# A change to a kernel

A Trainium2 kernel in Tile. Each change is traced through the code before it is run; then its result is given, and at the end why.

## The inputs

From the reference program:

~~~python
D_MODEL = 1024
BATCH = 1
SEQ = 512
DEPTH = 2
N_META = 16
N_A_LAYERS = DEPTH // 2
N_B_LAYERS = DEPTH - N_A_LAYERS
NORM_EPS = 1e-6
GDN_QK_HEADS = 8
GDN_V_HEADS = 16
GDN_DK = 128
GDN_DV = 128
GDN_CONV = 4
GDN_CHUNK = 64
GDN_QK_W = GDN_QK_HEADS * GDN_DK
GDN_V_W = GDN_V_HEADS * GDN_DV
GDN_CONV_W = 2 * GDN_QK_W + GDN_V_W
GDN_IN_W = GDN_CONV_W + GDN_V_W + 2 * GDN_V_HEADS
MLA_HEADS = 16
MLA_NOPE = 128
MLA_ROPE = 64
MLA_V = 128
MLA_Q_RANK = 256
MLA_KV_RANK = 128
MLA_QK = MLA_NOPE + MLA_ROPE
MLA_V_W = MLA_HEADS * MLA_V
MLA_IN_W = MLA_Q_RANK + MLA_V_W
ROPE_THETA = 10000.0
Q_BLOCK = 128
DEPTH_2 = 1
CTX_LEN = 256
GRID_W = 64
EPS = 1e-6
MIX_WIDTH = D_MODEL
GLA_WIDTH = MIX_WIDTH // 2
DIFF_WIDTH = MIX_WIDTH - GLA_WIDTH
GLA_HEADS = 4
GLA_DV = GLA_WIDTH // GLA_HEADS
GLA_DK = GLA_DV // 2
GLA_QK = GLA_HEADS * GLA_DK
GLA_GATE_RANK = 16
GLA_GATE_NORM = 16.0
GLA_CHUNK = 64
DIFF_HEADS = 4
DIFF_DV = DIFF_WIDTH // DIFF_HEADS
DIFF_DH = DIFF_DV // 2
def setup_inputs(seed=0):
    out = dict(first_inputs(seed))
    for name, value in second_inputs(seed + 1).items():
        if name != "x":
            out[name + "_2"] = value
    return out
def setup_inputs(seed=0):
    import zlib
    import numpy as np
    out = dict(_drawn_inputs(seed))
    spreads = {}
    factors = {'post_norm': 2.68,
     'gdn_out_norm': 2.867,
     'kv_norm': 4.585,
     'kv_latent_norm': 3.91,
     'mla_q_latent_norm': 8.0,
     'ctx_2': 2.813,
     'b_mod_2': 7.285,
     'norm1_g_2': 8.0,
     'gla_gate_up_2': 3.482,
     'gla_gate_bias_2': 8.0,
     'gla_norm_g_2': 8.0,
     'diff_q_norm_g_2': 8.0,
     'diff_k_norm_g_2': 8.0,
     'diff_lambda_q_2': 64.0,
     'diff_lambda_k_2': 8.0,
     'diff_norm_g_2': 64.0,
     'norm2_g_2': 8.0}
    for name, (base, spread) in spreads.items():
        noise = np.random.default_rng([zlib.crc32(name.encode()), seed]).standard_normal(out[name].shape)
        drawn = base * np.exp(spread * noise) if base else spread * noise
        out[name] = __import__('jax').numpy.asarray(drawn.astype(out[name].dtype))
    for name, factor in factors.items():
        out[name] = (out[name] * factor).astype(out[name].dtype)
    return out
~~~

## The kernel

This version passes the check below. Parts that the changes do not touch are left out, as marked.

~~~python
import math
import numpy as np
import concourse.bass as bass
import concourse.tile as tile
from concourse import mybir
F32 = mybir.dt.float32
F32R = mybir.dt.float32r
BF16 = mybir.dt.bfloat16
AF = mybir.ActivationFunctionType
ALU = mybir.AluOpType
AX = mybir.AxisListType
PSUM = bass.MemoryType.PSUM
DRAM = bass.MemoryType.DRAM
T = 528
# ... lines 15 to 19 left out
def _units(w, kt, mt):
    K, M = w.shape
# ... lines 22 to 27 left out
VEC = {}
def _layout(inp):
# ... lines 30 to 32 left out
    def add(name, a, vs=vecs):
        VEC[name] = (sum(v.shape[1] for v in vs), a.shape[1], vs is vecs2)
        vs.append(a)
# ... lines 36 to 53 left out
    cw = inp["gdn_conv_w"][0].reshape(4, 32, 128)
    add("conv", np.ascontiguousarray(cw.transpose(2, 1, 0).reshape(128, 128)))
# ... lines 56 to 96 left out
    out["wmo"] = np.ascontiguousarray(mo.reshape(16, 128, 1024))
    ctx = inp["ctx_2"][0]
    out["ctxT"] = np.ascontiguousarray(ctx.T.reshape(8, 128, 256).transpose(1, 0, 2).reshape(128, 2048))
# ... lines 100 to 126 left out
    for h in (64, 32, 16, 8, 4, 2, 1):
        same = (i[:, None] // (2 * h)) == (i[None, :] // (2 * h))
        lv.append((same & ((i[:, None] // h) != (i[None, :] // h))).astype(f))
# ... lines 130 to 136 left out
class K:
    def __init__(self, tc, ins, outs, dbg):
        self.tc, self.nc, self.ins, self.outs, self.dbg = tc, tc.nc, ins, outs, dbg
        self.n, self.nt = 0, NT
    def uid(self, s):
        self.n += 1
        return f"{s}{self.n}"
    def setup(self, es):
        tc, nc = self.tc, self.nc
        self.cp = es.enter_context(tc.tile_pool(name="cp", bufs=1))
        self.wp = es.enter_context(tc.tile_pool(name="wp", bufs=1))
# ... lines 148 to 151 left out
        mk = self.wp.tile([128, 1024], F32, tag="raw", name="mk", bufs=2)
        nc.scalar.dma_start(mk[:, 0:256], self.ins["consts"][:, 384:640])
        maskf, maskq = mk[:, 0:128], mk[:, 128:256]
        nv = self.ins["vecs"].shape[1]
# ... lines 156 to 170 left out
    def close_psum(self):
        self.pes.close()
    def v(self, name, i=0, n=1):
        o, _, second = VEC[name]
# ... lines 175 to 179 left out
    def psf(self):
        return self.pc.tile([128, 512], F32, tag="f", name=self.uid("pf"), bufs=2)
    def weights(self, src, lo_eng=None, pool=None, n=2):
        nc = self.nc
        F = src.shape[1]
        raw = self.wp.tile([128, F], F32, tag="raw", name=self.uid("raw"), bufs=2)
        pool = pool or self.wp
        nc.sync.dma_start(raw, src)
        hi = pool.tile([128, F], F32R, tag="whi", name=self.uid("whi"), bufs=n)
        lo = pool.tile([128, F], F32R, tag="wlo", name=self.uid("wlo"), bufs=n)
        for o in range(0, F, 512):
            c = slice(o, min(o + 512, F))
            nc.scalar.activation(hi[:, c], raw[:, c], AF.Copy)
            (lo_eng or nc.gpsimd).tensor_tensor(lo[:, c], raw[:, c], hi[:, c].bitcast(F32), op=ALU.subtract)
        return hi, lo
    def split(self, hi, lo, src, lo_eng=None):
        nc = self.nc
        nc.scalar.activation(hi, src, AF.Copy)
        (lo_eng or nc.vector).tensor_tensor(lo, src, hi.bitcast(F32), op=ALU.subtract)
# ... lines 199 to 205 left out
    def rsqrt(self, out, s, mul, add, shape_n):
        nc = self.nc
        p = s.shape[0]
# ... lines 209 to 211 left out
    def tok_bcast(self, sq, width, wins, parts, bank):
        nc = self.nc
        pt = bank()
# ... lines 215 to 219 left out
        out = [bank()[:, 0:n] for _, n in parts]
# ... lines 221 to 226 left out
def gdn(k, es, Gp):
    tc, nc = k.tc, k.nc
    ins = k.ins
    pool = lambda name, **kw: es.enter_context(tc.tile_pool(name=name, bufs=1, **kw))
    pp, pm, px = (pool(n, space=PSUM) for n in ("pp", "pm", "px"))
    bank = lambda p, n: p.tile([128, 512], F32, tag="b", name=k.uid("b"), bufs=n)
    pP, pM, pX = (lambda: bank(pp, 2)), (lambda: bank(pm, 3)), (lambda: bank(px, 3))
# ... lines 234 to 246 left out
    with tc.tile_pool(name="x0", bufs=1) as xp:
# ... lines 248 to 268 left out
    def step(n):
        for g_ in bg[:]:
            for _ in range(n):
# ... lines 272 to 279 left out
    def proj(src, evac, M=128):
        todo = pend[:]
        pend.clear()
        hi, lo = k.weights(src)
# ... lines 284 to 353 left out
    def conv_silu(src, ti):
        xc = xcs[nconv[0] % 2]
        nconv[0] += 1
        proj(src, lambda o, n, ps: nc.scalar.activation(xc[:, 3 + o:3 + o + n], ps, AF.Copy))
# ... lines 358 to 378 left out
    BT = ((0, 8), (8, 16))
    D = [k.dr.tile([4, 4 * (e - a), 1024], F32, name=f"D{a}") for a, e in BT]
# ... lines 381 to 385 left out
    def qk_head(g, pA):
        for s in range(2):
# ... lines 388 to 395 left out
            pend.append(lambda s=s, tk=tk, tk0=tk0, psm=psm: qk_back(g, s, tk, tk0, psm))
        pend.append(lambda: grams(g, pA))
# ... lines 398 to 405 left out
    def grams(g, pA):
        K_, Q_ = Kt[g], Qt[g]
        pgs = []
        for B in (K_, Q_):
# ... lines 410 to 413 left out
            pgs.append(pg)
# ... lines 415 to 444 left out
    def inv_batch(bt):
        h0, h1 = BT[bt]
        n = 16 * (h1 - h0)
        Ms = [G("lan")[:n, 0:512].rearrange("p (j i) -> p j i", j=16) for _ in range(2)]
        src = D[bt].rearrange("b h f -> (b h) f")
        for a in range(2):
            nc.sync.dma_start(Ms[a].rearrange("p j i -> p (j i)"), src[:, 512 * a:512 * a + 512])
        nc.sync.dma_start(D0[bt][0].rearrange("h (j i) -> j h i", j=16), Gm[:, h0:h1, 0])
        M0 = wk.tile([8, 16, 16], F32, tag="l0", name=k.uid("lan0"), bufs=2)[:h1 - h0]
        nc.sync.dma_start(M0.rearrange("p j i -> p (j i)"), D0[bt][0])
        Tt = wk.tile([128, 32, 32], F32, tag="t4k", name=k.uid("lanT"), bufs=1)[:n]
        T0 = wk.tile([8, 16, 16], F32, tag="l0", name=k.uid("lanT0"), bufs=2)[:h1 - h0]
# ... lines 457 to 463 left out
        def meta():
            yield from subst(lambda j: M0[:, j], T0, h1 - h0, 16, nc.vector)
            nc.sync.dma_start(D0[bt][1], T0.rearrange("p j i -> p (j i)"))
            nc.sync.dma_start(Gm[:, h0:h1, 0], D0[bt][1].rearrange("h (j i) -> j h i", j=16))
# ... lines 468 to 470 left out
    def pair_T(g):
# ... lines 472 to 479 left out
        for hh_ in range(2):
# ... lines 481 to 489 left out
            st.append((h, tdh, udh, Np, U1))
# ... lines 491 to 507 left out
        for h in (2 * g, 2 * g + 1):
# ... lines 509 to 512 left out
            kds.append((h, kd, kd0))
# ... lines 514 to 528 left out
    def scan(g):
        vt, vt0 = Vt.pop(g)
# ... lines 531 to 563 left out
        for i in range(2):
            h = 2 * g + i
            tk, tk0 = norms(G1[h][:, 16:T], o0[:, i], 1.0 / 128, EPS, "ro")
            pend.append(lambda h=h, tk=tk, tk0=tk0: onorm_back(h, tk, tk0))
# ... lines 568 to 574 left out
    def v_pair(g):
        vt = []
        vt0 = wk.tile([16, 2, 128], F32, tag="vt0", name=k.uid("vt0"), bufs=3)
        for i in range(2):
# ... lines 579 to 587 left out
            vt.append(t)
        Vt[g] = vt, vt0
    Y = {}
# ... lines 591 to 594 left out
    def z_split(h):
        Y[h] = [Gp.tile([128, T], F32R, tag="G", name=f"Y{h}_{i}", bufs=NG) for i in range(2)]
# ... lines 597 to 622 left out
        z_head(h)
    v_pair(4)
    step(99)
    pair_T(4)
    for g in range(4, 8):
        if g < 7:
            pair_T(g + 1)
        scan(g)
        if g < 7:
            v_pair(g + 1)
        for h in range(3 * g - 8, 3 * g - 5):
            z_head(h)
        for h in range(4 * g - 16, min(4 * g - 12, 13)):
            z_split(h)
    for h in range(13, 16):
        z_split(h)
    return [Y[h] for h in range(16)]
def gdn_out(k, Y, h1, bgw):
    tc, nc, ins = k.tc, k.nc, k.ins
    with tc.tile_pool(name="go", bufs=1, reuse_waits="tile") as gop:
        wk = k.wk = gop
        o2 = gop.tile([128, 8, T], F32, name="o2")
        sq = gop.tile([128, T], F32, name="osq")
        two = lambda ap: ap.rearrange("p (a b) -> p a b", a=2)
        for m in range(8):
            ps = k.ps2()
            for half in range(2):
                hi, lo = k.weights(ins["wgo"][2 * m + half])
                for i in range(8):
                    h = 8 * half + i
                    Gh, Gl = Y[h]
                    k.mm3([ps[:, 0, 0:264], ps[:, 1, 0:264]], (hi[:, 128 * i:128 * i + 128], lo[:, 128 * i:128 * i + 128]),
                          [(Gh[:, o:o + 264], Gl[:, o:o + 264]) for o in (0, 264)], h == 0, h == 15)
            pv = ps[:, :, 0:264]
            nc.scalar.activation(two(o2[:, m]), pv, AF.Copy)
            if m == 0:
                nc.scalar.activation(two(sq), pv, AF.Square)
            else:
                s = wk.tile([128, T], F32, tag="t", name=k.uid("w"), bufs=3)
                nc.scalar.activation(two(s), pv, AF.Square)
                nc.vector.tensor_tensor(sq, sq, s, op=ALU.add)
            bgw()
        xs = []
        xd = ins["xT"].rearrange("p (k t) -> p k t", k=8)
        for i in range(8):
            x = wk.tile([128, T], F32, tag="x", name=k.uid("x"), bufs=3)
            nc.sync.dma_start(x, xd[:, i])
            xs.append(x)
        rb = k.tok_bcast(sq, 1024, CH, H2, k.ps1)
        for i in range(8):
            s = wk.tile([128, T], F32, tag="t", name=k.uid("w"), bufs=3)
# ... lines 674 to 680 stand in the diff
    two = lambda ap: ap.rearrange("p (a b) -> p a b", a=2)
    e2 = ExitStack()
    ga = es.enter_context(tc.tile_pool(name="ga", bufs=1, side="right", reuse_waits="tile"))
    at = e2.enter_context(tc.tile_pool(name="at", bufs=1, side="right", reuse_waits="tile"))
    ropet = at.tile([128, 2, T], F32, name="ropet")
    nc.scalar.dma_start(ropet.rearrange("p a t -> p (a t)"), ins["rope"])
    k.rope_t = ropet
    ckv = [at.tile([128, T], F32R, name=f"ckv{i}") for i in range(2)]
    cq = [at.tile([128, 2, 512], F32R, name=f"cq{i}") for i in range(2)]
    KR = [at.tile([128, T], F32R, name=f"KR{i}") for i in range(2)]
    gq = at.tile([128, 2], F32, name="gq")
    nc.vector.tensor_scalar(gq, k.v("ql", 0, 2), 192.0 ** -0.5, None, op0=ALU.mult)
    with tc.tile_pool(name="hn1", bufs=1, reuse_waits="tile") as hp:
        k.wk = hp
        def tmp(n=T, dt=F32, nm="t"):
            return hp.tile([128, n], dt, tag="t", name=k.uid(nm), bufs=4)
        hh = hp.tile([128, 8, 512], F32R, name="mh")
        hl = hp.tile([128, 8, 512], F32R, name="ml")
        sq = hp.tile([128, T], F32, name="msq")
        wkd = []
        for j in range(2):
            w = k.wp.tile([128, 1024], F32, tag="raw", name=f"wkd{j}", bufs=2)
            nc.sync.dma_start(w, ins["wkd"][j])
            wkd.append(w)
        wq = [k.weights(ins["wmi"][m]) for m in range(2)]
        pk = [k.ps2() for _ in range(2)]
        pq = [k.ps1() for _ in range(2)]
        for i in range(8):
            a = hp.tile([128, T], F32, tag="a", name=k.uid("a"), bufs=2)
            nc.scalar.activation(a, h1[:, i], AF.Copy, scale=k.v("kvn", i))
            g = k.v("pre1", i)
            nc.scalar.activation(hh[:, i], h1[:, i, 16:T], AF.Copy, scale=g)
            nc.vector.scalar_tensor_tensor(hl[:, i], h1[:, i, 16:T], g, hh[:, i].bitcast(F32), op0=ALU.mult, op1=ALU.subtract)
            if i == 0:
                nc.scalar.activation(sq, h1[:, i], AF.Square)
            else:
                s = tmp()
                nc.scalar.activation(s, h1[:, i], AF.Square)
                (nc.gpsimd if i < 6 else nc.vector).tensor_tensor(sq, sq, s, op=ALU.add)
            for j in range(2):
                for b, (o, n) in enumerate(H2):
                    nc.tensor.matmul(pk[j][:, b, 0:n], wkd[j][:, 128 * i:128 * i + 128], a[:, o:o + n], start=i == 0, stop=i == 7)
            for m in range(2):
                k.mm3([pq[m]], tuple(x[:, 128 * i:128 * i + 128] for x in wq[m]), [(hh[:, i], hl[:, i])], i == 0, i == 7)
        rb = k.tok_bcast(sq, 1024, CH, H2, k.psf)
        rs = hp.tile([128, T], F32, name="rs1")
        for a, (o, n) in enumerate(H2):
            nc.scalar.activation(rs[:, o:o + n], rb[a], AF.Copy)
        cc, kr, sqc = tmp(), tmp(), tmp()
        nc.vector.tensor_tensor(two(cc), pk[0][:, :, 0:264], two(rs), op=ALU.mult)
        nc.vector.tensor_tensor(two(kr), pk[1][:, :, 0:264], two(rs), op=ALU.mult)
        nc.scalar.activation(sqc, cc, AF.Square)
        rb = k.tok_bcast(sqc, 128, CH, H2, k.psf)
        for a, (o, n) in enumerate(H2):
            nc.vector.scalar_tensor_tensor(cc[:, o:o + n], cc[:, o:o + n], k.v("kvl"), rb[a], op0=ALU.mult, op1=ALU.mult)
        k.split(ckv[0], ckv[1], cc)
        rope(k, kr, KR, 0, T, lambda s: tmp(s[1]))
        cqf = [tmp(512) for _ in range(2)]
        sq2 = [tmp(512) for _ in range(2)]
        for m in range(2):
            nc.vector.tensor_tensor(cqf[m], pq[m], rs[:, 16:T], op=ALU.mult)
            nc.scalar.activation(sq2[m], cqf[m], AF.Square)
        nc.vector.tensor_tensor(sq2[0], sq2[0], sq2[1], op=ALU.add)
        rb, = k.tok_bcast(sq2[0], 256, [(128 * c, 128) for c in range(4)], [(0, 512)], k.psf)
        for m in range(2):
            nc.vector.scalar_tensor_tensor(cqf[m], cqf[m], gq[:, m:m + 1], rb, op0=ALU.mult, op1=ALU.mult)
# ... lines 747 to 752 stand in the diff
                k.mm3([ps], tuple(x[:, 128 * i:128 * i + 128] for x in w), [(hh[:, i], hl[:, i])], i == 0, i == 7)
            sz = ga.tile([128, 512], F32, name=f"sz{h}")
            nc.vector.tensor_tensor(sz, ps, rs[:, 16:T], op=ALU.mult)
# ... lines 756 to 762 stand in the diff
    k.wk = at2
    pools = [e2.enter_context(tc.tile_pool(name=n, bufs=1, space=PSUM, reuse_waits="tile")) for n in ("psc", "ppt", "ppo", "ppj")]
    bank = lambda i, n: pools[i].tile([128, 512], F32, tag="b", name=k.uid("b"), bufs=n)
    pSC, pPT, pPO, pPJ = (lambda: bank(0, 3)), (lambda: bank(1, 2)), (lambda: bank(2, 1)), (lambda: bank(3, 2))
    tmp = lambda s, nm="t": at2.tile(list(s), F32, tag="t", name=k.uid(nm), bufs=3)
    Q, Kk, V, AB = {}, {}, {}, {}
    def proj(g):
        wq = k.weights(ins["wqu"][g])
        wk_ = k.weights(ins["wku"][g])
        ps = pPJ()
        for i in range(2):
            k.mm3([ps], tuple(w[:, 512 + 128 * i:640 + 128 * i] for w in wq), [(cq[0][:, i], cq[1][:, i])], i == 0, i == 1)
        qr = tmp((128, 512))
        nc.scalar.activation(qr, ps, AF.Copy)
        ab = [at2.tile([128, 512], F32R, tag="ab", name=k.uid("A"), bufs=4) for _ in range(2)]
        rope(k, qr, ab, 16, 512, tmp, True)
        for e in range(2):
            h = 2 * g + e
            AB[h] = ab[e]
            ps = pPJ()
            for i in range(2):
                k.mm3([ps], tuple(w[:, 256 * e + 128 * i:256 * e + 128 * i + 128] for w in wq), [(cq[0][:, i], cq[1][:, i])], i == 0, i == 1)
            Q[h] = [at2.tile([128, 512], F32R, tag="q", name=k.uid("q"), bufs=8) for _ in range(2)]
            k.split(Q[h][0], Q[h][1], ps)
            Kk[h] = [at2.tile([128, T], F32R, tag="k", name=k.uid("k"), bufs=8) for _ in range(2)]
            for o, n in H2:
                ps = pPJ()
                k.mm3([ps[:, 0:n]], tuple(w[:, 128 * e:128 * e + 128] for w in wk_), [(ckv[0][:, o:o + n], ckv[1][:, o:o + n])], True, True)
                k.split(Kk[h][0][:, o:o + n], Kk[h][1][:, o:o + n], ps[:, 0:n])
            V[h] = [at2.tile([128, 5, 128], F32R, tag="V", name=k.uid("V"), bufs=8) for _ in range(2)]
            for grp in ((1, 2, 3, 4), (0,)):
                ps = pPJ()
                n = CH[grp[0]][1]
                m = len(grp)
                for j, c in enumerate(grp):
                    o = CH[c][0]
                    for p, (a, b) in enumerate(((1, 0), (0, 1), (0, 0))):
                        nc.tensor.matmul(ps[:n, 128 * j:128 * j + 128], ckv[a][:, o:o + n], wk_[b][:, 256 + 128 * e:384 + 128 * e], start=p == 0, stop=p == 2)
                vh, vl = (x[:n, grp[0]:grp[0] + m].rearrange("p c d -> p (c d)") for x in V[h])
                k.split(vh, vl, ps[:n, 0:128 * m])
    Ps = {}
    def scores(h):
        (qh, ql), (kh, kl) = Q[h], Kk[h]
        ab = AB[h]
        e = h % 2
        hi_rows = slice(64 * e, 64 * e + 64)
        Ps[h] = []
        for t in range(4):
            nk = 144 + 128 * t
            qc = slice(128 * t, 128 * t + 128)
            parts = [(o, n, pSC()[:, 0:n]) for o, n in (H2 if nk > 512 else ((0, nk),))]
            d0 = nk - 128
            for o, n, ap in parts:
                kc = slice(o, o + n)
                nc.tensor.matmul(ap, qh[:, qc], kh[:, kc], start=True, stop=False)
                nc.tensor.matmul(ap, ql[:, qc], kh[:, kc], start=False, stop=False)
                nc.tensor.matmul(ap, qh[:, qc], kl[:, kc], start=False, stop=False)
                nc.tensor.matmul(ap, ab[:, qc], KR[0][:, kc], start=False, stop=False)
                last = o + n == nk
                nc.tensor.matmul(ap, ab[hi_rows, qc], KR[1][hi_rows, kc], start=False, stop=not last)
                if last:
                    nc.tensor.matmul(ap[:, d0 - o:d0 - o + 128], k.identb, k.maskq, start=False, stop=True)
            st = at2.tile([128, 8], F32, tag="st", name=k.uid("st"), bufs=8)
            P = at2.tile([128, nk], F32, tag=f"P{t}", name=k.uid("P"), bufs=2)
            for j, (o, n, ap) in enumerate(parts):
                nc.vector.tensor_reduce(st[:, j:j + 1], ap, axis=AX.X, op=ALU.max, negate=True)
            if len(parts) > 1:
                nc.vector.tensor_tensor(st[:, 0:1], st[:, 0:1], st[:, 1:2], op=ALU.min)
            for j, (o, n, ap) in enumerate(parts):
                nc.scalar.activation(P[:, o:o + n], ap, AF.Exp, bias=st[:, 0:1], accum_out=st[:, 2 + j:3 + j])
            if len(parts) > 1:
                nc.vector.tensor_tensor(st[:, 2:3], st[:, 2:3], st[:, 3:4], op=ALU.add)
            nc.vector.reciprocal(st[:, 4:5], st[:, 2:3])
            nc.gpsimd.tensor_scalar(P, P, st[:, 4:5], None, op0=ALU.mult)
            Ps[h].append(P)
    def values(h):
        P = Ps.pop(h)
        po = pPO()
        for c, (o, n) in enumerate(CH):
            t0 = max(c - 1, 0)
            pt = pPT()
            for t in range(t0, 4):
                nc.tensor.transpose(pt[:n, 128 * t:128 * t + 128], P[t][:, o:o + n], k.ident)
            cols = slice(128 * t0, 512)
            ph = at2.tile([128, 512], F32R, tag="PT", name=k.uid("ph"), bufs=6)
            pl = at2.tile([128, 512], F32R, tag="PT", name=k.uid("pl"), bufs=6)
            k.split(ph[:n, cols], pl[:n, cols], pt[:n, cols])
            vs = [v[:n, c] for v in V[h]]
            for p, (a, b) in enumerate(((1, ph), (0, pl), (0, ph))):
                nc.tensor.matmul(po[:, cols], vs[a], b[:n, cols], start=c == 0 and p == 0, stop=c == 4 and p == 2)
        nc.vector.tensor_tensor(SZ[h], po, SZ[h], op=ALU.mult)
    proj(0)
    scores(0)
    for g in range(8):
        scores(2 * g + 1)
        if g < 7:
            proj(g + 1)
        values(2 * g)
        if g < 7:
            scores(2 * g + 2)
# ... lines 863 to 876 stand in the diff
                    Y.append([gop.tile([128, 512], F32R, name=f"Z{a}{h}") for a in "hl"])
                    k.split(Y[h][0], Y[h][1], SZ[h], nc.gpsimd if h % 4 == 3 else nc.vector)
# ... lines 879 to 890 stand in the diff
                nc.scalar.activation(sq, pss[m], AF.Square)
            else:
# ... lines 893 to 898 stand in the diff
            nc.vector.scalar_tensor_tensor(s, o2[:, i], k.v("post1", i), rb, op0=ALU.mult, op1=ALU.mult)
            (nc.gpsimd if i % 2 else nc.vector).tensor_tensor(h1[:, i, 16:T], s, h1[:, i, 16:T], op=ALU.add)
    es.close()
def rope(k, src, dst, o, n, tmp, stack=False):
    nc = k.nc
    cos, sin = k.rope_t[:, 0, o:o + n], k.rope_t[:, 1, o:o + n]
    sw = tmp((128, n))
    src = src[:, 0:n]
    for g in range(2):
        for s in range(2):
            a, b = 64 * g + 32 * s, 64 * g + 32 * (1 - s)
            nc.scalar.dma_start(sw[a:a + 32, :], src[b:b + 32, :])
    t = tmp((128, n))
    nc.gpsimd.tensor_tensor(sw, sw, sin, op=ALU.mult)
    nc.vector.tensor_tensor(t, src, cos, op=ALU.mult)
    nc.vector.tensor_tensor(t, t, sw, op=ALU.add)
    if not stack:
        k.split(dst[0], dst[1], t)
        return
    A, B = dst
    nc.scalar.activation(A[0:64], t[0:64], AF.Copy)
    nc.scalar.activation(B[64:128], t[64:128], AF.Copy)
    nc.vector.tensor_tensor(A[64:128], t[0:64], A[0:64].bitcast(F32), op=ALU.subtract)
    nc.vector.tensor_tensor(B[0:64], t[64:128], B[64:128].bitcast(F32), op=ALU.subtract)
class Part:
    def __init__(self, k, pool, n, bank, nt=4, shared={}):
        self.k, self.pool, self.n, self.bank, self.nt, self.shared = k, pool, n, bank, nt, shared
    def tmp(self, tag="t", dt=F32, n=None, bufs=None):
        if tag in self.shared:
            tag, bufs = self.shared[tag], None
        return self.pool.tile([128, n or self.n], dt, tag=tag, name=self.k.uid(tag), bufs=bufs or self.nt)
    def st(self):
        return self.pool.tile([128, 16], F32, tag="st", name=self.k.uid("st"), bufs=6)
    def chunks(self, ap):
        return ap.rearrange("p (c i) -> p c i", i=128)
    def transpose(self, src):
        k = self.k
        pt = self.bank()
        for c in range(self.n // 128):
            k.nc.tensor.transpose(pt[:, 128 * c:128 * c + 128], src[:, 128 * c:128 * c + 128], k.ident)
        return pt[:, 0:self.n]
    def squares(self, src):
        nc = self.k.nc
        sq = self.tmp("sq", bufs=1)
        for i in range(8):
            if i == 0:
                nc.scalar.activation(sq, src[i], AF.Square)
            else:
                t = self.tmp()
                nc.scalar.activation(t, src[i], AF.Square)
                nc.vector.tensor_tensor(sq, sq, t, op=ALU.add)
        return sq
    def rows(self, sq):
        self.k.wk = self.pool
        return self.k.tok_bcast(sq, 1024, [(128 * c, 128) for c in range(self.n // 128)], [(0, self.n)], self.bank)[0]
    def diff_norm(self, ps, dst, hd, tab, gain=None):
# ... lines 955 to 978 left out
    def gates(self, ps, cum, tot):
# ... lines 980 to 982 left out
        for z in range(2):
            es, gs = [], []
            for t in range(2):
                pg = self.bank()[:, 0:n]
# ... lines 987 to 991 left out
                es.append(e)
                gs.append(g)
# ... lines 994 to 997 left out
            for t in range(2):
# ... lines 999 to 1002 left out
                pc = self.bank()[:, 0:n]
# ... lines 1004 to 1019 left out
                    nc.scalar.activation(e, e, AF.Exp, scale=1.0 / 16)
                else:
                    nc.scalar.activation(e, cum[:, z, t], AF.Exp, scale=1.0 / 16)
                nc.vector.tensor_tensor(e, e, gk[:, t], op=ALU.mult)
                nc.scalar.activation(kdt[:, z, t].rearrange("p c d -> p (c d)"), self.transpose(e), AF.Copy)
    def state_step(self, S, z, kdt, vt, c, et, first=False):
        nc = self.k.nc
        ps = self.bank()
        for t in range(2):
            for e in range(2):
                nc.tensor.matmul(ps[64 * e:64 * e + 64, 128 * t:128 * t + 128], kdt[:, z, t, c, 64 * e:64 * e + 64],
                                 vt[:, c, 128 * (2 * t + e):128 * (2 * t + e) + 128], start=True, stop=True)
        for t in range(2):
            if first:
                nc.vector.tensor_copy(S[:, z, t], ps[:, 128 * t:128 * t + 128])
            else:
                nc.vector.scalar_tensor_tensor(S[:, z, t], S[:, z, t], et[:, z, t, c:c + 1], ps[:, 128 * t:128 * t + 128], op0=ALU.mult, op1=ALU.add)
    def finish(self, ps, gain, mul, y, guard):
        k, nc = self.k, self.k.nc
        k.wk = self.pool
        sq, z = self.tmp("fn"), self.tmp("fn")
        st, r = self.st(), self.st()
        if guard:
            nc.vector.tensor_scalar(z, ps, 2.0 ** 66, -2.0 ** 66, op0=ALU.min, op1=ALU.max)
            ps = z
            nc.scalar.activation(sq, z, AF.Square, scale=2.0 ** -32)
        else:
            nc.scalar.activation(sq, ps, AF.Square)
        nc.vector.tensor_reduce(st[:, 0:4], sq.rearrange("p (c d) -> p c d", d=128), axis=AX.X, op=ALU.add)
        if guard:
            nc.vector.tensor_scalar(st[:, 4:8], st[:, 0:4], 2.0 ** 64, None, op0=ALU.is_lt)
            nc.vector.tensor_scalar(st[:, 0:4], st[:, 0:4], 2.0 ** 63, None, op0=ALU.min)
            k.rsqrt(r[:, 0:4], st[:, 0:4], 2.0 ** 64 / 128, EPS, 4)
            nc.vector.tensor_tensor(r[:, 0:4], r[:, 0:4], st[:, 4:8], op=ALU.mult)
        else:
            k.rsqrt(r[:, 0:4], st[:, 0:4], 1.0 / 128, EPS, 4)
        nc.vector.tensor_tensor(self.chunks(z), self.chunks(ps), r[:, 0:4, None].to_broadcast([128, 4, 128]), op=ALU.mult)
        pt = self.transpose(z)
        if mul is None:
            nc.vector.tensor_scalar(y, pt, gain, 1.0 - (0.8 - 0.6), op0=ALU.mult, op1=ALU.mult)
        else:
            nc.vector.scalar_tensor_tensor(y, pt, gain, mul, op0=ALU.mult, op1=ALU.mult)
class Context:
    def __init__(self, k, out, es):
        self.k = k
        nc, ins = k.nc, k.ins
        self.kdc = out.tile([128, 2, 512], F32, name="kdc")
        self.vdc = out.tile([128, 2, 512], F32, name="vdc")
        self.St = out.tile([128, 2, 2, 128], F32, name="St")
        self.md = out.tile([128, 64], F32, name="md")
        cx = self.cx = es.enter_context(k.tc.tile_pool(name="cx", bufs=1, reuse_waits="tile"))
        k.vec2 = self.vec2 = cx.tile([128, ins["vecs2"].shape[1]], F32, name="cvec2")
        nc.scalar.dma_start(k.vec2, ins["vecs2"])
        k.gup = self.gup = cx.tile([64, 256], F32, name="cgup")
        nc.scalar.dma_start(k.gup, ins["gup"])
        self.sc = cx.tile([128, 16], F32, name="sc")
        nc.scalar.activation(self.sc, k.v("c", 0, 16), AF.Silu)
# ... lines 1077 to 1084 stand in the diff
        k, nc = self.k, self.k.nc
# ... lines 1086 to 1094 stand in the diff
                nc.tensor.matmul(ps[:, s:s + 1], acc, k.ones[:, 0:1], start=True, stop=True)
            for s in range(ns):
                nc.vector.tensor_tensor(self.md[:, 48 * s + m:48 * s + m + 1], ps[:, s:s + 1], k.v("bmod", m), op=ALU.add)
        self.m += n
        for at, o, nm in ((16, 8, "n1"), (16, 56, "n1"), (40, 32, "n2")):
            if self.m - n < at <= self.m:
                nc.vector.scalar_tensor_tensor(self.md[:, o:o + 8], self.md[:, o:o + 8], 1.0, k.v(nm, 0, 8), op0=ALU.add, op1=ALU.mult)
    def prepare(self):
        k, nc = self.k, self.k.nc
        self.part = Part(k, self.cx, 256, k.psf, 8, {"dn": "t", "ge": "t", "gg": "t"})
        wk = k.wk
        ct = [self.ct[:, i] for i in range(8)]
        rb = self.part.rows(self.part.squares(ct))
        for i in range(8):
            nc.vector.scalar_tensor_tensor(ct[i], ct[i], self.md[:, 56 + i:57 + i], rb, op0=ALU.mult, op1=ALU.mult)
            nc.scalar.activation(ct[i], ct[i], AF.Identity, bias=self.md[:, 48 + i:49 + i])
        k.wk = wk
    def projT(self, src):
        k = self.k
        w = self.raw(src)
        M = src.shape[1] // 8
        ps = k.psf()
        for i in range(8):
            k.nc.tensor.matmul(ps[:M, 0:256], w[:, M * i:M * i + M], self.ct[:, i], start=i == 0, stop=i == 7)
        return ps[:M, 0:256]
    def projV(self, j, dst):
        k, nc = self.k, self.k.nc
        pss = [k.psf() for _ in range(2)]
        for u in range(4):
            w = self.raw(k.ins["w2t"][4 * j + u])
            for c in range(2):
                for i in range(2):
                    nc.tensor.matmul(pss[c], self.ct[:, 2 * u + i, 128 * c:128 * c + 128], w[:, 512 * i:512 * i + 512], start=u + i == 0, stop=u + i == 4)
        for c in range(2):
            nc.scalar.activation(dst[:, c], pss[c], AF.Copy)
    def states(self, cx):
        k, nc, ins, P = self.k, self.k.nc, self.k.ins, self.part
        wk = k.wk
        k.vec2, k.gup = self.vec2, self.gup
        cum = cx.tile([128, 2, 2, 256], F32, name="ccum")
        tot = cx.tile([128, 2, 2, 2], F32, name="ctot")
        P.gates(self.projT(ins["w2g"]), cum, tot)
        gk = cx.tile([128, 2, 256], F32, name="cgk")
        for t in range(2):
            nc.scalar.activation(gk[:, t], self.projT(ins["w2c"][t]), AF.Copy)
        gv = cx.tile([128, 2, 512], F32, name="cgv")
        self.projV(0, gv)
        for hd in range(4):
            P.diff_norm(self.projT(ins["w2c"][2 + hd]), self.kdc, hd, None, k.v("dkg", 0, 128))
        self.projV(1, self.vdc)
        kdt = cx.tile([128, 2, 2, 2, 128], F32, name="ckdt")
        P.kd(gk, cum, tot, kdt)
        et = cx.tile([128, 2, 2, 2], F32, name="cet")
# ... lines 1148 to 1152 left out
def block2(k, h1, out_d, ctx):
    tc, nc, ins = k.tc, k.nc, k.ins
    from contextlib import ExitStack
    es, eb, e1 = ExitStack(), ExitStack(), ExitStack()
    h = [h1[:, i, 16:T] for i in range(8)]
    md = ctx.md
# ... lines 1159 to 1168 left out
    bank = lambda p, n: (lambda: p.tile([128, 512], F32, tag="b", name=k.uid("b"), bufs=n))
    pJ, pG, pN = bank(pj_, 4), bank(pg_, 2), bank(pn_, 2)
    hp = e1.enter_context(tc.tile_pool(name="hx", bufs=1, side="right", reuse_waits="tile"))
# ... lines 1172 to 1183 left out
    def projT(*srcs):
        ws = [k.weights(s) for s in srcs]
        pss = [pJ()[:s.shape[1] // 8] for s in srcs]
        for i in range(8):
            for w, ps in zip(ws, pss):
                M = ps.shape[0]
                k.mm3([ps], tuple(x[:, M * i:M * i + M] for x in w), [(xs[0][:, i], xs[1][:, i])], i == 0, i == 7)
        return pss
    def projV(j, dst):
        pss = [pJ() for _ in range(4)]
        for u in range(4):
            w = k.weights(ins["w2t"][4 * j + u])
            for c in range(4):
                for i in range(2):
                    kk = 2 * u + i
                    for p, (a, b) in enumerate(((1, 0), (0, 1), (0, 0))):
                        nc.tensor.matmul(pss[c], xs[a][:, kk, 128 * c:128 * c + 128], w[b][:, 512 * i:512 * i + 512],
                                         start=kk == 0 and p == 0, stop=kk == 7 and p == 2)
        for c in range(4):
            nc.scalar.activation(dst[:, c], pss[c], AF.Copy)
# ... lines 1204 to 1209 left out
    at = gl.tile([128, 4, 512], F32, name="glat")
    k.vec2 = gl.tile([128, ins["vecs2"].shape[1]], F32, name="vec2")
# ... lines 1212 to 1242 left out
    for z, order in ((0, (0, 1, 2, 3)), (1, (3, 2, 1, 0))):
        for c in order:
            nc.gpsimd.tensor_copy(SS[:, c, z], ctx.St[:, z])
            if c != order[-1]:
                PG.state_step(ctx.St, z, kdt, gv, c, et)
# ... lines 1248 to 1264 left out
    for li, hf in enumerate((64, 32, 16, 8, 4, 2, 1)):
        nb = 256 // hf
        for t in range(2):
            D = gl.tile([128, 2, 512], F32, tag="D", name=k.uid("D"), bufs=2)
# ... lines 1269 to 1297 left out
        ps = pG()
# ... lines 1299 to 1304 left out
    e1.close()
    e1 = ExitStack()
    mp = eb.enter_context(tc.tile_pool(name="mp", bufs=1, reuse_waits="tile"))
    mix = [mp.tile([128, 8, 512], F32R, name=f"mix{i}") for i in range(2)]
# ... lines 1309 to 1311 left out
    pSC = lambda: psc.tile([128, 2, 512], F32, tag="b", name=k.uid("sc"), bufs=2).rearrange("p a b -> p (a b)")
    pPT, pPO, pMI = bank(ppt, 2), bank(ppo, 1), bank(pmi, 1)
# ... lines 1314 to 1316 left out
    def qk_parts(hd):
# ... lines 1318 to 1321 left out
        for c in range(6):
            nc.tensor.transpose(pk[:, 128 * c:128 * c + 128], ctx.kdc[:, c, hc] if c < 2 else kdx[:, c - 2, hc], k.ident)
        Qs = [df.tile([128, 512], F32R, tag="q", name=k.uid("q"), bufs=4) for _ in range(2)]
        KH = [df.tile([128, 768], F32R, tag="kh", name=k.uid("kh"), bufs=4) for _ in range(2)]
# ... lines 1326 to 1334 left out
    def dscores(hd, t, parts):
# ... lines 1336 to 1339 left out
        for comp in range(2):
# ... lines 1341 to 1348 left out
            Ps.append(P)
# ... lines 1350 to 1354 left out
    def dvalues(hd, t, P):
        if t == 0:
            po[hd] = pPO()
        hc, qc = slice(128 * hd, 128 * hd + 128), slice(128 * t, 128 * t + 128)
        for half in range(2):
            pt = pPT()
            for c in range(3):
                nc.tensor.transpose(pt[:, 128 * c:128 * c + 128], P[:, 384 * half + 128 * c:384 * half + 128 * c + 128], k.ident)
            aT = df.tile([128, 384], F32, tag="aT", name=k.uid("aT"), bufs=4)
            nc.scalar.activation(aT, pt[:, 0:384], AF.Copy)
            for c in range(3):
                j = 3 * half + c
                v = ctx.vdc[:, j, hc] if j < 2 else vdx[:, j - 2, hc]
                nc.tensor.matmul(po[hd][:, qc], aT[:, 128 * c:128 * c + 128], v, start=j == 0, stop=j == 5)
        if t == 3:
            y = PD.tmp("y")
            PD.finish(po[hd], k.v("dng"), None, y, True)
            k.split(mix[0][:, 4 + hd], mix[1][:, 4 + hd], y)
    units = [(hd, t) for hd in range(4) for t in range(4)]
    parts, wait = {0: qk_parts(0)}, []
    for j, (hd, t) in enumerate(units):
        wait.append((hd, t, dscores(hd, t, parts[hd])))
        if t == 1 and hd < 3:
            parts[hd + 1] = qk_parts(hd + 1)
        if len(wait) > 2:
            dvalues(*wait.pop(0))
    for u in wait:
        dvalues(*u)
    e1.close()
    e1 = ExitStack()
    pf_, pw_ = psum(es, "pf", "pw")
    pF, pW = bank(pf_, 6), bank(pw_, 2)
    wo = e1.enter_context(tc.tile_pool(name="wo", bufs=1, reuse_waits="tile"))
    PW = Part(k, wo, 512, pW, 3)
    sqs = wo.tile([128, 512], F32, name="sqs")
    for m0 in (0, 4):
        ws = [k.weights(ins["w2o"][m], pool=wo, n=4) for m in range(m0, m0 + 4)]
        pss = [pF() for _ in ws]
        for i in range(8):
            for w, ps in zip(ws, pss):
                k.mm3([ps], tuple(x[:, 128 * i:128 * i + 128] for x in w), [(mix[0][:, i], mix[1][:, i])], i == 0, i == 7)
        for m, ps in zip(range(m0, m0 + 4), pss):
            nc.vector.scalar_tensor_tensor(h[m], ps, gt1(m), h[m], op0=ALU.mult, op1=ALU.add)
            if m == 0:
                nc.scalar.activation(sqs, h[m], AF.Square)
            else:
                s = PW.tmp()
                nc.scalar.activation(s, h[m], AF.Square)
                nc.vector.tensor_tensor(sqs, sqs, s, op=ALU.add)
    fp = es.enter_context(tc.tile_pool(name="fx", bufs=1, side="right", reuse_waits="tile"))
    xs = [fp.tile([128, 8, 512], F32R, name=f"fx{i}") for i in range(2)]
    rb = PW.rows(sqs)
    for i in range(8):
        split_modulated(PW, A2, sh2, rb, xs, i)
# ... lines 1409 to 1414 stand in the diff
        pss = [pF() for _ in ws]
        for i in range(8):
            for w, ps in zip(ws, pss):
                k.mm3([ps], tuple(x[:, 128 * i:128 * i + 128] for x in w), [(xs[0][:, i], xs[1][:, i])], i == 0, i == 7)
        g = fp.tile([128, 512], F32, tag="t", name=k.uid("g"), bufs=4)
        nc.scalar.activation(g, pss[0], AF.Silu)
        nc.vector.tensor_tensor(g, g, pss[1], op=ALU.mult)
        k.split(hid[0][:, j], hid[1][:, j], g)
    for m in range(8):
        ps = pF()
        for (a, b) in ((0, 8), (8, 16), (16, 22)):
            w = k.weights(ins["wfo"][m][:, 128 * a:128 * b])
            for i in range(a, b):
                k.mm3([ps], tuple(x[:, 128 * (i - a):128 * (i - a) + 128] for x in w), [(hid[0][:, i], hid[1][:, i])], i == 0, i == 21)
        y = fp.tile([128, 512], F32, tag="t", name=k.uid("y"), bufs=4)
        nc.vector.scalar_tensor_tensor(y, ps, gt2(m), h[m], op0=ALU.mult, op1=ALU.add)
        nc.scalar.dma_start(out_d[:, 512 * m:512 * m + 512], y)
    es.close()
def program(tc, ins, outs, dbg=()):
    from contextlib import ExitStack
    with ExitStack() as es:
        k = K(tc, ins, outs, dbg)
        k.setup(es)
        e0 = ExitStack()
        Gp = e0.enter_context(tc.tile_pool(name="Gp", bufs=1, side="right", reuse_waits="tile"))
        with ExitStack() as e1:
            Y = gdn(k, e1, Gp)
        k.open_psum()
        hp = es.enter_context(tc.tile_pool(name="hp", bufs=1, reuse_waits="tile"))
        h1 = hp.tile([128, 8, T], F32, name="h1")
# ... lines 1445 to 1451 stand in the diff
        e0.close()
        if "h1" in dbg:
            k.nc.sync.dma_start(outs["h1"], h1.rearrange("p k t -> p (k t)"))
# ... lines 1455 to 1461 stand in the diff
            return
        block2(k, h1, outs["out"], ctx)
def kernel(**inputs):
    import concourse.bacc as bacc
    from concourse.bass_utils import run_bass_kernel_spmd
    arrays = _layout({n: np.asarray(a) for n, a in inputs.items()})
    nc = bacc.Bacc("TRN2", target_bir_lowering=False, num_devices=1)
    ins = {n: nc.dram_tensor(n, a.shape, mybir.dt.from_np(a.dtype), kind="ExternalInput").ap() for n, a in arrays.items()}
    out = nc.dram_tensor("out_0", (128, 8 * 512), F32, kind="ExternalOutput").ap()
    with tile.TileContext(nc, schedule_with_timeline_sim=True) as tc:
        program(tc, ins, {"out": out})
    r = run_bass_kernel_spmd(nc, [arrays], core_ids=[0])
    y = np.asarray(r.results[0]["out_0"]).reshape(128, 8, 512)
    return np.ascontiguousarray(y.transpose(2, 1, 0).reshape(1, 512, 1024))
~~~

## The check

Each version is built for the chip and then run in the instruction-level simulator with its race detector on. The run must end, and the outputs must be finite and agree with the reference within bounds. A version can fail by a data race, a semaphore race, a deadlock, NaN or inf, wrong values, a read of memory that it has not written, or a refusal by the build. The simulator fills memory that was never written with NaN and refuses most reads of bytes that still belong to an earlier tile. Tile gives a tile its slot at its first write; tiles of one tag take their slots in the order in which the code first writes them, while other ready work may be reordered; a deadlock over slots is found when the kernel is built.

## Change 1, to the kernel above

~~~diff
--- before.py
+++ after.py
@@ -674,7 +674,7 @@
             for a, (o, n) in enumerate(H2):
                 nc.vector.scalar_tensor_tensor(s[:, o:o + n], o2[:, i, o:o + n], k.v("post0", i), rb[a], op0=ALU.mult, op1=ALU.mult)
             (nc.gpsimd if i % 2 else nc.vector).tensor_tensor(h1[:, i], s, xs[i], op=ALU.add)
-def mla(k, h1, bgw, fill, close):
+def mla(k, h1, bgw, fill, close, ctx):
     tc, nc, ins = k.tc, k.nc, k.ins
     from contextlib import ExitStack
     es = ExitStack()
@@ -747,6 +747,8 @@
             k.split(cq[0][:, m], cq[1][:, m], cqf[m])
         SZ = []
         for h in range(16):
+            if h == 1:
+                fill()
             w = k.weights(ins["wmi"][2 + h])
             ps = k.ps1()
             for i in range(8):
@@ -756,7 +758,6 @@
             nc.scalar.activation(sz, sz, AF.Silu)
             SZ.append(sz)
             bgw()
-        fill()
     close()
     k.close_psum()
     at2 = e2.enter_context(tc.tile_pool(name="at2", bufs=1, reuse_waits="tile"))
@@ -863,14 +864,16 @@
         values(2 * g + 1)
     e2.close()
     pop = es.enter_context(tc.tile_pool(name="pop", bufs=1, space=PSUM, reuse_waits="tile"))
-    pOP = lambda: pop.tile([128, 512], F32, tag="b", name=k.uid("b"), bufs=8)
+    pOP = lambda: pop.tile([128, 512], F32, tag="b", name=k.uid("b"), bufs=7)
     with tc.tile_pool(name="mo", bufs=1, reuse_waits="tile") as gop:
         k.wk = gop
+        ctx.use(gop, 3, lambda: pop.tile([128, 512], F32, tag="m", name=k.uid("b"), bufs=1))
         Y = []
         o2 = gop.tile([128, 8, 512], F32, name="mo2")
         sq = gop.tile([128, 512], F32, name="mosq")
-        ws = [k.weights(ins["wmo"][2 * m], pool=gop, n=4) for m in range(4)]
-        pss = [pOP() for _ in range(8)]
+        pool = lambda m: k.wp if m % 2 else gop
+        ws = [k.weights(ins["wmo"][2 * m], pool=pool(m)) for m in range(4)]
+        pss = [pOP() for _ in range(7)]
         for i in range(8):
             if i % 4 == 0:
                 for h in range(2 * i, 2 * i + 8):
@@ -879,12 +882,15 @@
             for w, ps in zip(ws, pss):
                 k.mm3([ps], tuple(x[:, 128 * i:128 * i + 128] for x in w), [Y[i]], i == 0, False)
         def half(m, j):
-            w = k.weights(ins["wmo"][2 * m + j], pool=gop, n=4)
+            w = k.weights(ins["wmo"][2 * m + j], pool=pool(m))
             for i in range(8):
                 k.mm3([pss[m]], tuple(x[:, 128 * i:128 * i + 128] for x in w), [Y[8 * j + i]], j + i == 0, j == 1 and i == 7)
-        for m in range(4, 8):
+        for m in range(4, 7):
             half(m, 0)
         for m in range(8):
+            if m == 1:
+                pss.append(pOP())
+                half(7, 0)
             half(m, 1)
             nc.scalar.activation(o2[:, m], pss[m], AF.Copy)
             if m == 0:
@@ -893,6 +899,7 @@
                 s = gop.tile([128, 512], F32, tag="t", name=k.uid("w"), bufs=3)
                 nc.scalar.activation(s, pss[m], AF.Square)
                 nc.vector.tensor_tensor(sq, sq, s, op=ALU.add)
+            bgw()
         rb, = k.tok_bcast(sq, 1024, [(128 * c, 128) for c in range(4)], [(0, 512)], pOP)
         for i in range(8):
             s = gop.tile([128, 512], F32, tag="t", name=k.uid("w"), bufs=3)
@@ -1077,8 +1084,11 @@
         self.ct = cx.tile([128, 8, 256], F32, name="ct")
         nc.scalar.dma_start(self.ct.rearrange("p k t -> p (k t)"), ins["ctxT"])
         self.m = 0
+        self.use(cx, 3, k.psf)
+    def use(self, pool, nraw, bank):
+        self.mp, self.nraw, self.bank = pool, nraw, bank
     def raw(self, src):
-        t = self.cx.tile([128, src.shape[1]], F32, tag="cw", name=self.k.uid("cw"), bufs=3)
+        t = self.mp.tile([128, src.shape[1]], F32, tag="cw", name=self.k.uid("cw"), bufs=self.nraw)
         self.k.nc.sync.dma_start(t, src)
         return t
     def modulation(self, n):
@@ -1086,9 +1096,9 @@
         for m in range(self.m, min(self.m + n, 48)):
             raw = self.raw(k.ins["wmod"][m])
             ns = 2 if m < 16 else 1
-            ps = k.psf()
+            ps = self.bank()
             for s in range(ns):
-                acc = self.cx.tile([128, 128], F32, tag="acc", name=k.uid("acc"), bufs=2)
+                acc = self.mp.tile([128, 128], F32, tag="acc", name=k.uid("acc"), bufs=2)
                 nc.vector.tensor_scalar(acc, raw[:, 0:128], self.sc[:, 8 * s:8 * s + 1], None, op0=ALU.mult)
                 for i in range(1, 8):
                     nc.vector.scalar_tensor_tensor(acc, raw[:, 128 * i:128 * i + 128], self.sc[:, 8 * s + i:8 * s + i + 1], acc, op0=ALU.mult, op1=ALU.add)
@@ -1409,6 +1419,8 @@
     e1.close()
     eb.close()
     ff = es.enter_context(tc.tile_pool(name="ff", bufs=1, side="right", reuse_waits="tile"))
+    ctx.use(ff, 2, pF)
+    ctx.modulation(8)
     hid = [ff.tile([128, 22, 512], F32R, name=f"hid{i}") for i in range(2)]
     for j in range(22):
         ws = [k.weights(ins["wfi"][2 * j + a]) for a in range(2)]
@@ -1445,7 +1457,7 @@
         cxo = es.enter_context(tc.tile_pool(name="cxo", bufs=1, reuse_waits="tile"))
         ecx = ExitStack()
         ctx = Context(k, cxo, ecx)
-        steps = [(lambda n=n: ctx.modulation(n)) for n in (3, 3, 3, 3, 2, 2)] + [ctx.prepare] + [lambda: None] + [(lambda: ctx.modulation(2))] * 16
+        steps = [(lambda n=n: ctx.modulation(n)) for n in (3, 3, 3, 3, 2, 2)] + [ctx.prepare] + [lambda: None] + [lambda: None, lambda: ctx.modulation(1)] * 8 + [lambda: ctx.modulation(2)] * 8
         steps = iter(steps)
         bgw = lambda: next(steps)()
         gdn_out(k, Y, h1, bgw)
@@ -1455,7 +1467,7 @@
         def fill():
             with tc.tile_pool(name="cx2", bufs=1, reuse_waits="tile") as cx:
                 ctx.states(cx)
-        mla(k, h1, bgw, fill, ecx.close)
+        mla(k, h1, bgw, fill, ecx.close, ctx)
         if "h2" in dbg:
             k.nc.sync.dma_start(outs["h2"].rearrange("p (k t) -> p k t", k=8), h1[:, :, 16:T])
         if "stop2" in dbg:
~~~

### Trace

1. Hunks in order.
 - `mla` gains `ctx`.
 - `fill()` moves from after the z loop to the head of trip h = 1, still inside pool `hn1`.
 - The output stage cuts PSUM tag `b` in `pop` from 8 to 7 buffers and adds tag `m` with 1. `ctx.use(gop, 3, ...)` redirects modulation scratch. The `whi`/`wlo` tiles alternate between `gop` and `k.wp`, 2 buffers each. `pss` starts at 7 and its eighth entry comes at m = 1. `bgw()` is called per m.
 - `Context` gains `use`. `raw` and `acc` now come from `self.mp`, and the bank from `self.bank`.
 - `block2` calls `ctx.use(ff, 2, pF)` and `ctx.modulation(8)`.
 - `steps` is re-cut, and the call of `mla` passes `ctx`.

2. Step counts. `gdn_out` calls `bgw` 8 times: six modulations (3+3+3+3+2+2 = 16), `prepare`, and an empty step. The z loop calls it 16 times: `[None, modulation(1)] * 8`, so `self.m` goes 16 to 24. The output loop calls it 8 times with `modulation(2)`, so 24 to 40. `block2` adds 8, giving 48. That is 32 entries for 32 calls, so `next(steps)` never runs dry.

3. Modulation columns. The test `self.m - n < at <= self.m` for at = 16 fires at the sixth call (14 < 16 <= 16). For at = 40 it fires at the last call in the output loop (38 < 40 <= 40), and columns 32 to 39 are written by then. Columns 40 to 47 come from `ctx.modulation(8)` before the `gt2(m)` reads in the last loop of `block2`. The order of these writes is sound.

4. Early `fill`. Does `states` need anything made later? It reads `self.ct`, normalised by `prepare` in the seventh `bgw` of `gdn_out`. It also uses `self.vec2`, `self.gup`, `raw` (still `cx`, 3 buffers) and `k.psf`. None of these comes from the z loop, and pool `cx` is still open at h = 1. `cx2` lay inside `hn1` before as well. The end of `states` is left out, so its restoring of `k.wk` cannot be read, but the z loop's visible lines take nothing from `k.wk`. This closes.

5. PSUM in the output stage. 7 + 1 tiles of 512 fp32 are 8 banks, and the Trainium skill gives 8 banks of 2 KiB per partition. At m = 1, `pss.append(pOP())` is first written by `half(7, 0)`. It takes the slot of `pss[0]`, whose readers, the Copy into `o2[:, 0]` and the Square for m = 0, are already written. No cycle arises. `tok_bcast` then asks for two banks, in the slots of `pss[1]` and `pss[2]`, whose readers also come earlier. `half(7, 1)` uses `pss[7]` with start false and its group opened in `half(7, 0)`. Each group has its own bank, so no start clears another's bits.

6. Weights. The four initial pairs are m = 0, 2 in `gop` and m = 1, 3 in `k.wp`, each with 2 buffers, so all four live together. m = 4 reuses the slot of m = 0 after the loop over i has finished with it. m = 5 does the same in `k.wp`, and `half(7, 0)` and `half(1, 1)` follow in written order. Widths are 1024 throughout. This closes.

7. Operands of the moved modulation. `raw` and `acc` come from `gop`, and the bank from `pop`. But the arithmetic is `nc.vector.tensor_scalar(acc, raw[:, 0:128], self.sc[:, 8 * s:8 * s + 1], ...)`. Where does `self.sc` live at that time? The constructor says `self.sc = cx.tile([128, 16], F32, name="sc")`, and `cx` was entered on the stack `es` passed in, which is `ecx`. The diff does not move it. `mla` receives `ecx.close` as `close` and calls `close()` after the z loop, before `at2` is opened.

8. So from the first `bgw()` of the output loop, `self.m` = 24, `modulation(2)` reads `self.sc` after its pool has been closed. The before version had every modulation finished in the z loop, 16 + 32 = 48, so it never did this. `self.vec2` also lives in `cx`; whether `bmod` and `n2` lie in it is in left-out lines, and the finding does not need it.

9. Are the bytes of `sc` taken by others? `at2` is opened right after `close()` on the same default side where `cx` ended. The printed tags of `at2` alone are large: `q` 8 x 2048 = 16384 bytes, `k` 8 x 2112 = 16896, `V` 8 x 2560 = 20480, `PT` 6 x 2048 = 12288, `ab` 8192, and P0 to P3 with 2 buffers each, 2 x 4 x (144 + 272 + 400 + 528) = 10752. That is 84992 bytes before `t` and `st`. `cx` begins where `at2` now begins, and `sc` is among its first tiles, behind `vec2` and a 1 KiB `gup`. Some `at2` tile covers it. After `e2.close()`, `mo` takes the same region.

10. What follows from the order? A tile's release depends on all of its accessors. The release of `sc` therefore waits for the `tensor_scalar` and `scalar_tensor_tensor` of the output loop. The `at2` tile over those bytes cannot have its slot before that release. The output loop's modulation takes its bank from `pop`, which reuses the banks of the attention stage, and `acc` has 2 buffers, so its later calls wait for attention banks to be released, and those for their own uses. The chain is: `at2` tile, release of `sc`, modulation in the output loop, `pop` bank, release of the attention banks, `at2` tile. It is a cycle of slot waits, found at build.

11. If the release were instead fixed at `close()`, ignoring later readers, the same read would meet bytes overwritten by `at2` or `mo` tiles. That would be a read of another tile's data. Either way the version cannot deliver correct `md` columns 24 to 47.

12. The block2 part. `ctx.modulation(8)` reads `self.sc` again, long after the pool has gone. `ff` grows by 2 x 4096 + 2 x 512 = 9216 bytes; the total cannot be formed, as `cp` is left out. The `pF` banks (6, tag `b`) are free to rotate at that point.

13. Weighing. The step counts, banks, weights and the early `fill` hold. The certain fault on every schedule is the use of `self.sc` after `ecx.close`. With the release waiting on all accessors, the forecast is a deadlock over slots found at build, with a stale read as the second possibility.

Verdict before the run: it deadlocks (chance of passing: 4 in 100).

### Result

The version deadlocked.

~~~text
DeadlockException: Deadlock detected!
Tile whi1673_9940 (needed by I-9942, InstActivation from kernel.py::192) is waiting for a slot of tag 'whi' of pool 'wp' (bufs=2); all of that tag's slots are held by whi1613_9682, whi1616_9690.
Tile raw1764_10308 (needed by I-10309, InstDMACopy from kernel.py::187) is waiting for a slot of tag 'raw' of pool 'wp' (bufs=2); all of that tag's slots are held by raw1672_9938, raw1675_9946.
Tile b1629_9731 (needed by I-9732, InstMatmult from kernel.py::205) is waiting for a slot of tag 'b' of pool 'ppj' (bufs=2); all of that tag's slots are held by b1618_9694, b1624_9718.
If the tiles on a line above must be live at the same time, raise bufs= for their tag or give some of them another tag.
  line 1483, in kernel: with tile.TileContext(nc, schedule_with_timeline_sim=True) as tc:
~~~

## Trying a fix

Steps 7, 8 and 10 name it: `sc` is read after `ecx.close`. By uid count `b1618` and `b1624` are `proj(0)` banks, unevacuated because `at2` tiles wait on `cx`; `whi1613` and `whi1616` are its weights. Where `bmod` and `n2` live is in left-out lines, so they get lasting copies too.

~~~diff
--- before.py
+++ after.py
@@ -1080,6 +1080,9 @@
         k.gup = self.gup = cx.tile([64, 256], F32, name="cgup")
         nc.scalar.dma_start(k.gup, ins["gup"])
-        self.sc = cx.tile([128, 16], F32, name="sc")
-        nc.scalar.activation(self.sc, k.v("c", 0, 16), AF.Silu)
+        self.sc = out.tile([128, 80], F32, name="sc")
+        nc.scalar.activation(self.sc[:, 0:16], k.v("c", 0, 16), AF.Silu)
+        nc.vector.tensor_copy(self.sc[:, 16:64], k.v("bmod", 0, 48))
+        nc.vector.tensor_copy(self.sc[:, 64:72], k.v("n1", 0, 8))
+        nc.vector.tensor_copy(self.sc[:, 72:80], k.v("n2", 0, 8))
         self.ct = cx.tile([128, 8, 256], F32, name="ct")
         nc.scalar.dma_start(self.ct.rearrange("p k t -> p (k t)"), ins["ctxT"])
@@ -1105,9 +1108,9 @@
                 nc.tensor.matmul(ps[:, s:s + 1], acc, k.ones[:, 0:1], start=True, stop=True)
             for s in range(ns):
-                nc.vector.tensor_tensor(self.md[:, 48 * s + m:48 * s + m + 1], ps[:, s:s + 1], k.v("bmod", m), op=ALU.add)
+                nc.vector.tensor_tensor(self.md[:, 48 * s + m:48 * s + m + 1], ps[:, s:s + 1], self.sc[:, 16 + m:17 + m], op=ALU.add)
         self.m += n
-        for at, o, nm in ((16, 8, "n1"), (16, 56, "n1"), (40, 32, "n2")):
+        for at, o, g in ((16, 8, 64), (16, 56, 64), (40, 32, 72)):
             if self.m - n < at <= self.m:
-                nc.vector.scalar_tensor_tensor(self.md[:, o:o + 8], self.md[:, o:o + 8], 1.0, k.v(nm, 0, 8), op0=ALU.add, op1=ALU.mult)
+                nc.vector.scalar_tensor_tensor(self.md[:, o:o + 8], self.md[:, o:o + 8], 1.0, self.sc[:, g:g + 8], op0=ALU.add, op1=ALU.mult)
     def prepare(self):
         k, nc = self.k, self.k.nc
~~~

Every operand of a late `modulation` then lives in `cxo`, in `mp` or in the current bank, so closing `cx` no longer waits for the output loop. `cxo` grows by 320 bytes and `cx` loses 64, a small risk because the size of `cp` is not printed. The `ff` pool also carries 9216 bytes of new scratch. The step counts and banks hold, so passing is likely. Chance of passing: 81 in 100.

The patched version passed the check.

The pass confirms the cure: late modulation no longer reads `sc` from a closed pool. It does not prove that the `bmod` and `n2` copies are needed; that rests on left-out lines. The `n1` copy is not needed for this fault: `n1` is used only when `self.m` reaches 16, inside `gdn_out`, while `cx` is still open. The patched version was not run on a chip. No order or overlap is given up, only 256 net bytes and three copies. "Every operand" is false: `k.ones[:, 0:1]` is one too. Moving the `close()` call instead would have to keep `cx` open beside `at2` and until the `modulation(8)` of `block2`; whether the space allows that is not shown.

## Why change 1 failed

A tile's release waits for all its accessors, those written after its pool is closed included, and a pool opened over the same space waits for that release. If such a late reader also needs a tile or a bank that is freed only by work that needs the later pool, the waits close into a cycle. Before the change the z loop finished all 48 modulations ahead of `close()`, which protected `sc`. In `cxo`, open until the program ends, the tile no longer hands its space to `at2`.

On a chip. The build stops while the instructions are being ordered, so no program exists and nothing reaches a chip.

The trace in hindsight. Steps 7 to 10 decided it, and steps 2, 5 and 6 hold: the 32 `bgw` calls, the banks and the weights recount. Step 10 left the blocked tile unnamed; the message places the stall in `proj(0)`. Step 8 left open whether `bmod` and `n2` also depend on `cx`. The patched version copies them out together with `sc`, so its pass does not settle that. It does settle the space of `ff` from step 12 and the early `fill` of step 4. The condition of step 11 does not arise: the release waits for all accessors, so the build stops before any stale read.

To carry over. When work is moved past the point where a pool is closed, list every tile that work still reads or writes, constants set up in the constructor included. Redirecting the scratch tiles is not enough if one operand still lives in the closed pool and the moved work also needs a tile or a bank that is freed only by work that needs the pool opened over the same space.
